# Two-layer gated attention over latent and context tokens with modulation

A Trainium2 kernel in Tile, and a series of changes to it. Each change is traced through the code, then its result is given.

The kernel runs two attention layers over 1024 latent and 256 context tokens, and its projections and output products are three F32R matmuls each on high and low parts (`mm3`). In `Attention.run` each step takes two key tiles: TensorE writes scores to PSUM, ScalarE writes their exponentials into a `p` tile, and two steps later `do_av` multiplies that tile by V. Row maxima are found ahead of the scores on VectorE and sent to `s["crow"]`; GpSimd adds the exponentials up in an `acp` tile, and groups 1 and 3 are first summed by VectorE into `acd`, in two halves that wait in `self.chunks`. `total_up` sums over partitions with matmuls by `twos`, after which the total is inverted, spread and multiplied onto the output. Semaphore waits are derived from the accesses in the order in which the code issues them, and `manual_schedule` keeps PE and DVE in that order within `run`.

## The inputs

The reference program's inputs, by name, type and shape:

~~~text
x: float32 [1, 1024, 1024]
c: float32 [1, 1024]
ctx: float32 [1, 256, 1024]
c_ctx: float32 [1024]
l0_w_mod: float32 [1024, 3072]
l0_b_mod: float32 [3072]
l0_norm: float32 [1024]
l0_w_in: float32 [1024, 2560]
l0_q_norm: float32 [64]
l0_k_norm: float32 [64]
l0_w_out: float32 [1024, 1024]
l1_w_mod: float32 [1024, 3072]
l1_b_mod: float32 [3072]
l1_norm: float32 [1024]
l1_w_in: float32 [1024, 1696]
l1_kv_a_norm: float32 [256]
l1_w_kv_b: float32 [256, 2048]
l1_q_a_norm: float32 [384]
l1_w_q_b: float32 [384, 1536]
l1_q_norm: float32 [96]
l1_k_nope_norm: float32 [64]
l1_k_rope_norm: float32 [32]
l1_w_out: float32 [1024, 1024]
~~~

## The kernel

This version passes the check below. Parts that the changes do not touch are left out, as marked.

~~~python
from contextlib import ExitStack
import numpy as np
import concourse.bass as bass
import concourse.tile as tile
from concourse import mybir
from concourse.masks import make_identity
from concourse._compat import with_exitstack
F32 = mybir.dt.float32
F32R = mybir.dt.float32r
BF16 = mybir.dt.bfloat16
AF = mybir.ActivationFunctionType
ALU = mybir.AluOpType
AX = mybir.AxisListType
PSUM = bass.MemoryType.PSUM
DRAM = bass.MemoryType.DRAM
P = 128
D = 1024
KT = D // P
NL = 1024
NC = 256
NT = NL + NC
TL = NL // P
TT = NT // P
EPS = 1e-6
def raw(ap):
    return ap.bitcast(F32)
@with_exitstack
def hybrid_kernel(ctx: ExitStack, tc: tile.TileContext, ins: dict, out: bass.AP):
# ... lines 29 to 32 left out
    const = ctx.enter_context(tc.tile_pool(name="const", bufs=1))
    dram = ctx.enter_context(tc.tile_pool(name="dram", bufs=1, space=DRAM))
    ring = ctx.enter_context(tc.tile_pool(name="ring", bufs=2))
    rawp = ctx.enter_context(tc.tile_pool(name="raw", bufs=3))
    sm_pool = ctx.enter_context(tc.tile_pool(name="sm", bufs=3))
    ident = const.tile([P, P], F32, name="ident")
    make_identity(nc, ident)
    mhalf = const.tile([P, 8], F32, name="mhalf")
    pool.memset(mhalf, -0.5)
    twos = const.tile([P, 32], F32, name="twos")
    pool.memset(twos, 2.0)
    x1d = dram.tile([NT, D], F32, name="x1d")
    gated = [dram.tile([2, D], F32, name=f"gated{i}") for i in range(2)]
    q0h = dram.tile([8, P, NT], F32, name="q0h")
    q0l = dram.tile([8, P, NT], F32, name="q0l")
    k0h = dram.tile([2, P, NT], F32, name="k0h")
    k0l = dram.tile([2, P, NT], F32, name="k0l")
    q1h = dram.tile([16, 96, NL], F32, name="q1h")
    q1l = dram.tile([16, 96, NL], F32, name="q1l")
    k1h = dram.tile([8, P, NT], F32, name="k1h")
    k1l = dram.tile([8, P, NT], F32, name="k1l")
    qad = dram.tile([2, 3, P, NL], F32, name="qad")
    kr1h = dram.tile([32, NT], F32, name="kr1h")
    kr1l = dram.tile([32, NT], F32, name="kr1l")
    vd = [dram.tile([n, TT, P, 256], F32, name=f"vd{n}") for n in (1, 4)]
    sgd = [dram.tile([8, P, NT], F32, name="sgd0"), dram.tile([8, P, NL], F32, name="sgd1")]
    od = [dram.tile([8, P, NT], F32, name="od0"), dram.tile([8, P, NL], F32, name="od1")]
    def in_order(engine):
        return tc.manual_schedule(engines={engine})
    def split(hi, lo, src):
        act.copy(hi, src)
        dve.tensor_sub(lo, src, raw(hi))
    def mm3(ps, lh, ll, rh, rl, ks, first=True, last=True, between=None):
        ks = list(ks)
        for i, k in enumerate(ks):
            pe.matmul(ps, lhsT=lh(k), rhs=rh(k), start=first and i == 0, stop=False)
            pe.matmul(ps, lhsT=lh(k), rhs=rl(k), start=False, stop=False)
            pe.matmul(ps, lhsT=ll(k), rhs=rh(k), start=False, stop=last and i == len(ks) - 1)
            if between is not None:
                between(i)
    def staged(items, *stages):
        items = list(items)
        held = {}
        for t in range(len(items) + len(stages) - 1):
            for j, stage in enumerate(stages):
                i = t - j
                if 0 <= i < len(items):
                    held[i] = stage(items[i], held.get(i))
    def later(item, held):
        return held
    def rstd_of(small, ss, n, tag):
        w = ss.shape[-1]
        ms = small.tile([P, w], F32, name=tag + "_ms", tag=tag + "_ms")
        dve.tensor_scalar(ms, ss, 1.0 / n, EPS, op0=ALU.mult, op1=ALU.add)
        rs = small.tile([P, w], F32, name=tag + "_rs", tag=tag + "_rs")
        pool.tensor_tensor(rs, ms, mhalf[:, :w], op=ALU.pow)
        return rs
    def ring_pair(dtype=F32R):
        a = ring.tile([P, 4096], dtype, name="wa", tag="wa")
        b = ring.tile([P, 4096], dtype, name="wb", tag="wb")
        return a, b
    lo_turn = [0]
    def sub_any(lo, a, b, share):
        lo_turn[0] += 1
        eng = dve if share and lo_turn[0] % share == 0 else pool
        eng.tensor_sub(lo, a, b)
    def load_weight(w, kt, c0, cols, share=2, slot=None, todo=None):
# ... lines 100 to 105 left out
        for k in range(0, kt, step):
            for c in range(0, cols, wid):
                n = min(step, kt - k)
                def piece(k=k, n=n, c=c):
                    r = rawp.tile([P, 1024], F32, name="wraw", tag="wraw")
                    rv = r[:, : n * wid].rearrange("p (k n) -> p k n", n=wid)
                    ks, cs = slice(k, k + n), slice(c, c + wid)
                    sp.dma_start(rv, src[:, ks, cs])
                    for j in range(n):
                        act.copy(wh[:, k + j, cs], rv[:, j, :])
                        sub_any(wl[:, k + j, cs], rv[:, j, :], raw(wh[:, k + j, cs]), share)
                if todo is None:
                    piece()
                else:
                    todo.append(piece)
        return wh, wl
    fold = const.tile([P, 2], F32, name="fold")
    colsT = const.tile([P, 2, 32], F32, name="colsT")
    A = [const.tile([P, KT, 2], F32, name=f"A{i}") for i in range(2)]
    Bv = [const.tile([P, KT, 2], F32, name=f"B{i}") for i in range(2)]
    def cond_setup(sb, ps):
        rows = sb.tile([P, 1024], F32, name="condrows", tag="xt")[:16, :P]
# ... lines 128 to 130 left out
        t = ps.tile([P, 512], F32, name="tp", tag="tp")[:, :16]
        pe.transpose(t, rows, ident[:16, :16])
        th = const.tile([P, 16], F32, name="condth")
        act.activation(th, t, AF.Tanh, scale=0.5)
        u = const.tile([P, 16], F32, name="condu")
        dve.scalar_tensor_tensor(u, th, 1.0, t, op0=ALU.add, op1=ALU.mult)
        dve.tensor_scalar(s32[:, :, 0:2], u.rearrange("p (j k) -> p k j", k=KT), 0.5, None, op0=ALU.mult)
    def cols_setup(sb, ps):
        rows = sb.tile([P, 1024], F32, name="colrows", tag="xt")[:64, :P]
        for l in range(2):
            sp.dma_start(rows[32 * l:32 * l + 24, :], ins[f"l{l}_b_mod"].rearrange("(a p) -> a p", p=P))
            sp.dma_start(rows[32 * l + 24:32 * l + 32, :], ins[f"l{l}_norm"].rearrange("(a p) -> a p", p=P))
        t = ps.tile([P, 512], F32, name="tp", tag="tp")[:, :64]
        pe.transpose(t, rows, ident[:64, :64])
        dve.tensor_copy(colsT, t.rearrange("p (l j) -> p l j", l=2))
    def mod_sections(which, pool_of, bufs, rowp, ps_mod, ps_tp, lag):
        plan = {}
        at_step = 0
        for l, sec, half in which:
# ... lines 150 to 152 left out
            for k in range(KT):
                def load(k=k, st=st, w=w, c0=sec * D + half * 512):
                    st[k] = pool_of.tile([P, 512], F32, name="mraw", tag="mraw", bufs=bufs)
                    sp.dma_start(st[k], w[k * P:(k + 1) * P, c0:c0 + 512])
                plan.setdefault(at_step, []).append(load)
                at_step += 1
                if k % 4 == 3:
                    def mult(ks=range(k - 3, k + 1), st=st):
                        if ks[0] == 0:
                            st["pm"] = ps_mod.tile([P, 512], F32, name="pm", tag="pm")
                        for q in ks:
                            c = 32 * (q % 4)
                            pe.matmul(st["pm"][c:c + 32, :], lhsT=s32[:, q, :], rhs=st.pop(q), start=q < 4, stop=q >= 4)
                    plan.setdefault(at_step - 1 + lag, []).append(mult)
            def rows(st=st, half=half):
                st["row"] = rowp.tile([P, 512], F32, name="modrow", tag="w512")
                (act.copy if half else dve.tensor_copy)(st["row"], st["pm"])
            def end(st=st, l=l, sec=sec, half=half, cs=cs):
                if sec == 2:
                    brow = rowp.tile([P, 512], F32, name="modbrow", tag="w512")[:2, :]
# ... lines 173 to 175 left out
                    pg = ps_tp.tile([P, 512], F32, name="tp", tag="tp")[:2, :]
# ... lines 177 to 180 left out
                t = ps_tp.tile([P, 512], F32, name="tp", tag="tp")
# ... lines 182 to 189 left out
                else:
                    nw = colsT[:, l, 24 + k0:24 + k0 + 4].unsqueeze(2).broadcast_to([P, 4, 2])
                    s1 = const.tile([P, 4, 2], F32, name="mods1", tag="mods1")
# ... lines 193 to 201 left out
    def drain(gen):
        for _ in gen:
            pass
    def norm_rows(xt, small):
        junk = small.tile([P, D], BF16, name="junk", tag="junk", bufs=1)
        ss = small.tile([P, 1], F32, name="xss", tag="xss")
        act.activation(junk, xt, AF.Square, accum_out=ss)
        rs = rstd_of(small, ss, D, "x")
        dve.tensor_scalar(xt, xt, rs, None, op0=ALU.mult)
    def modulate(l, pair, xs, hT, ps_tp, tmpp, share=2, k2s=range(KT // 2)):
        cond = 1 if pair == 4 else 0
        hh, hl = hT[cond]
        cs = slice(0, 256) if cond else slice(pair * 256, pair * 256 + 256)
        for k2 in k2s:
            t = ps_tp.tile([P, 512], F32, name="tp", tag="tp")
# ... lines 217 to 220 left out
            h = tmpp.tile([P, 512], F32, name="hmod", tag="w512")
# ... lines 222 to 229 left out
    def h_cols(hT, tt):
        hh, hl = hT[0 if tt < TL else 1]
        cs = slice((tt % TL) * P, (tt % TL + 1) * P)
        return (lambda k: hh[:, k, cs]), (lambda k: hl[:, k, cs])
    def alloc_hT(st, name, n):
        tiles = st.enter_context(tc.tile_pool(name=name, bufs=1, reuse_waits="tile"))
        return tiles.tile([P, KT, n], F32R, name="hh"), tiles.tile([P, KT, n], F32R, name="hl")
    def gate_slice(l, c, m, s0, n, w, hT, ps_mm, wk):
        hh, hl = hT[0 if s0 < NL else 1]
        hs = slice(s0 % NL, s0 % NL + n)
        ms = slice(m * P, (m + 1) * P)
        ps = ps_mm.tile([P, 512], F32, name="mm", tag="mm")
        mm3(ps[:, :n], lambda k: w[0][:, k, ms], lambda k: w[1][:, k, ms],
            lambda k: hh[:, k, hs], lambda k: hl[:, k, hs], range(KT))
        th = wk.tile([P, 512], F32, name="gth", tag="w512")
# ... lines 245 to 247 left out
    class Attention:
# ... lines 249 to 262 left out
        def open_early(self, st):
            l = self.l
            self.kp = st.enter_context(tc.tile_pool(name=f"kp{l}", bufs=self.ops["kbufs"], side="right", reuse_waits="tile"))
            self.qp = st.enter_context(tc.tile_pool(name=f"qp{l}", bufs=self.ops["qbufs"], side="right", reuse_waits="tile"))
            self.ps_m = st.enter_context(tc.tile_pool(name=f"psm{l}", bufs=1, space=PSUM, side="right", reuse_waits="tile"))
        def open_late(self, st, stp):
            l = self.l
            self.op = st.enter_context(tc.tile_pool(name=f"op{l}", bufs=3 - l, reuse_waits="tile"))
            if not l:
                self.qp2 = stp.enter_context(tc.tile_pool(name="qp0b", bufs=1, reuse_waits="tile"))
            self.vp = stp.enter_context(tc.tile_pool(name=f"vp{l}", bufs=1 + l, reuse_waits="tile"))
            self.pp = stp.enter_context(tc.tile_pool(name=f"pp{l}", bufs=4, reuse_waits="tile"))
            self.ap = stp.enter_context(tc.tile_pool(name=f"ap{l}", bufs=2, reuse_waits="tile"))
            self.rd = st.enter_context(tc.tile_pool(name=f"rd{l}", bufs=4, space=DRAM))
            self.ps_s = stp.enter_context(tc.tile_pool(name=f"pss{l}", bufs=2, space=PSUM, reuse_waits="tile"))
            self.ps_o = stp.enter_context(tc.tile_pool(name=f"pso{l}", bufs=2, space=PSUM, reuse_waits="tile"))
        def load_v(self, u):
            key, w = u["vg"], self.ops["vw"]
            if key not in self.vcache:
                v = self.vp.tile([P, TT, w], F32, name="v", tag="v")
                c0 = key[1]
                sp.dma_start(v, vd[self.l][key[0]].rearrange("t p n -> p t n")[:, :, c0:c0 + w])
                self.vcache[key] = v
            return self.vcache[key]
        def do_max(self, u, step):
            s = self.state[id(u)]
            kind, i = step
            m = self.ps_m.tile([P, 1024], F32, name="mx", tag="mx")
            if kind == "lat":
# ... lines 292 to 294 left out
                dve.reduce_max(s["mA"][:, i:i + 1], m, axis=AX.X)
            else:
                for n in range(4):
                    q = 4 * i + n
# ... lines 299 to 301 left out
        def do_shift(self, u):
            s = self.state[id(u)]
            parts = [s[m] for m in ("mA", "mB") if m in s]
            def turn():
                t = self.spare
                if t is None:
                    t = self.ps_m.tile([P, 1024], F32, name="mx", tag="mx")
                t = t[:8, 256:512]
                for i, m in enumerate(parts):
                    pe.transpose(t[:, i * P:(i + 1) * P], m, ident)
                r = self.sm.tile([8, P], F32R, name="crow", tag="crow")
                if len(parts) == 2:
                    dve.reduce_max(r, t.rearrange("p (a b) -> p b a", a=2), axis=AX.X)
                else:
                    dve.tensor_copy(r, t[:, :P])
                sp.dma_start(raw(s["crow"]), raw(r))
            self.later((2, turn))
        def start_unit(self):
            u = self.units[self.started]
            s = self.ops["load"](u, self)
            if u["kind"] == "lat":
                s["mA"] = self.sm.tile([P, 8], F32, name="mA", tag="mA")
            s["mB"] = self.sm.tile([P, 8], F32, name="mB", tag="mB")
            self.state[id(u)] = s
            if u["kind"] == "lat":
                self.todo += [(u, ("lat", i)) for i in range(8)]
            self.todo += [(u, ("ctx", 0)), (u, ("ctx", 1))]
            self.started += 1
        def maxima(self, upto, limit):
            while self.done < upto:
                if not self.todo and self.started < min(limit, len(self.units)):
                    self.start_unit()
                if not self.todo:
                    break
                u, m = self.todo.pop(0)
                self.done += 1
                self.do_max(u, m)
                if m == ("ctx", 1):
                    self.do_shift(u)
        def do_scores(self, u, kts):
            s = self.state[id(u)]
            p2 = self.pp.tile([P, 2, 1024], F32, name="p", tag="p")
            for a, kt in enumerate(kts):
                ps = self.ps_s.tile([P, 1024], F32, name="st", tag="st")
                prods = self.ops["scores"](s, kt)
                for j, (lh, rf) in enumerate(prods):
                    for n in range(2):
                        pe.matmul(ps[:, n * 512:(n + 1) * 512], lhsT=lh, rhs=rf(n),
                                  start=(j == 0), stop=(j == len(prods) - 1))
                act.activation(p2[:, a, :], ps, AF.Exp, scale=self.ops["scale"])
            self.add_up(u, kts, p2)
            return p2
        def add_up(self, u, kts, p2):
            s = self.state[id(u)]
            i = u["kts"].index(kts[0]) // 2
            end = len(u["kts"]) // 2 - 1
            both = [p2[:, a, :] for a in range(2)]
            parts = s.setdefault("parts", [])
            def add(b):
                a = s.get("sum")
                t = self.ap.tile([P, 1024], F32, name="acp", tag="acp") if len(parts) == 2 else a
                pool.tensor_add(t, a, b)
                s["sum"] = t
            def more(b):
                if not parts:
                    s["sum"] = b
                parts.append(b)
                if len(parts) > 1:
                    add(b)
            if i == end and u is self.last_lat and self.l:
                more(s.pop("acd"))
                s["total"] = [s["sum"]] + both
                return
            if i in (1, 3):
                t = self.ap.tile([P, 1024], F32, name="acd", tag="acd")
                def chunk(n):
                    ns = slice(n * 512, n * 512 + 512)
                    dve.reduce_sum(t[:, ns], p2.rearrange("p a n -> p n a")[:, ns, :], axis=AX.X)
                self.chunks += [lambda: chunk(0), lambda: chunk(1)]
                s["acd"] = t
                return
            for b in both:
                more(b)
            if "acd" in s:
                more(s.pop("acd"))
            if i == end:
                s["total"] = [s["sum"]]
        def chunk(self):
            if self.chunks:
                self.chunks.pop(0)()
        def do_av(self, u, group, p2):
            s = self.state[id(u)]
            kts = u["kts"]
            if group[0] == kts[0]:
                s["av"] = self.ps_o.tile([P, 512], F32, name="av", tag="av")
                s["v"] = self.load_v(u)
            for a, kt in enumerate(group):
                for n in range(2):
                    pe.matmul(s["av"][64 * n:64 * n + 64, :], lhsT=s["v"][:, kt, u["vc"]:u["vc"] + 64],
                              rhs=p2[:, a, n * 512:(n + 1) * 512], start=kt == kts[0], stop=kt == kts[-1])
            if group[-1] == kts[-1]:
                self.finish(u)
                self.spare = s["av"]
        def later(self, *stages):
            for gap, fn in stages:
                self.deferred.append((self.step + gap, fn))
        def run_deferred(self, upto):
            due = sorted((d for d in self.deferred if d[0] <= upto), key=lambda d: d[0])
            self.deferred = [d for d in self.deferred if d[0] > upto]
            for d in due:
                d[1]()
        def finish(self, u):
            l, op, sm = self.l, self.op, self.sm
            s = self.state.pop(id(u))
            lat = u["kind"] == "lat"
            o = op.tile([P, 512], F32, name="os", tag="os")
            act.copy(o, s["av"])
            rb = op.tile([P, 512], F32, name="rb", tag="rb")
            sg = op.tile([P, 512], F32, name="sg", tag="sg")
            def parts(dst):
                if lat:
                    r = slice(64 * u["par"], 64 * u["par"] + 64)
                    return [(slice(64 * n, 64 * n + 64), dst[u["pair"], r, 512 * n:512 * n + 512], lambda t: t)
                            for n in range(2)]
                g = u["g"]
                return [(slice(0, P), dst[2 * g:2 * g + 2, :, NL:].rearrange("a p n -> p a n"),
                         lambda t: t.rearrange("p (a n) -> p a n", a=2))]
            for rows, src, view in parts(sgd[l]):
                sp.dma_start(view(sg[rows, :]), src)
            rrow = self.rd.tile([2, 512], F32, name="rrow", tag="rrow")
            cs = sm.tile([P, 8], F32, name="cs", tag="cs")
            def total_up():
                t = s["av"]
                for i, part in enumerate(s["total"]):
                    for q in range(4):
                        pe.matmul(t[32 * q:32 * q + 32, :256], lhsT=twos, rhs=part[:, q * 256:q * 256 + 256],
                                  start=i == 0, stop=i == len(s["total"]) - 1)
                act.copy(rb[:, :256], t[:, :256])
                for q in range(4):
                    sp.dma_start(cs[32 * q:32 * q + 32, :], rb[32 * q:32 * q + 1, :256])
            def invert():
                cr = sm.tile([P, 8], F32, name="cr", tag="cr")
                dve.reciprocal(cr, cs)
                sp.dma_start(rrow.rearrange("o (a b) -> (o a) b", b=8), cr)
            def spread():
                for n in range(2):
                    sp.dma_start(rb[64 * n:64 * n + 64, :], rrow[n:n + 1, :].broadcast_to([64, 512]))
            def scale():
                pool.tensor_mul(rb, rb, sg)
                pool.tensor_mul(o, o, rb)
            def store():
                for rows, dst, view in parts(od[l]):
                    sp.dma_start(dst, view(o[rows, :]))
            self.later((2, total_up), (4, invert), (6, spread), (8, scale), (10, store))
        def run(self, lead, ahead, extra, tail):
            held = []
            base = self.step
            pairs = [(t, u, u["kts"][i:i + 2]) for t, u in enumerate(self.units) for i in range(0, len(u["kts"]), 2)]
            with tc.manual_schedule(engines={mybir.EngineType.PE, mybir.EngineType.DVE}):
                for t, u, kts in pairs:
                    if kts[0] == u["kts"][0]:
                        for v in self.units[t:t + 2]:
                            self.load_v(v)
                        while self.started < min(t + 1 + ahead, len(self.units)):
                            self.start_unit()
                    self.maxima(self.step - base + 1 + lead, t + 1 + ahead)
                    self.chunk()
                    self.run_deferred(self.step)
                    if len(held) == 2:
                        self.do_av(*held.pop(0))
                    self.maxima(self.step - base + 2 + lead, t + 1 + ahead)
                    self.chunk()
                    held.append((u, kts, self.do_scores(u, kts)))
                    if extra and (self.step - base) % 4 == 2:
                        extra.pop(0)()
                    self.step += 2
                while self.chunks:
                    self.chunk()
                tail()
                for h in held:
# ... lines 482 to 485 left out
        def flush(self):
            self.run_deferred(1 << 30)
    def fetch_o(l, tt, r, ks):
        cs = slice(tt * P, (tt + 1) * P)
        sp.dma_start(r.rearrange("p (k n) -> p k n", n=P)[:, ks, :], od[l][ks, :, cs].rearrange("k p n -> p k n"))
    def fetch_first(l, n):
        rs = [rawp.tile([P, D], F32, name="oraw", tag="wraw") for _ in range(n)]
        for tt, r in enumerate(rs):
            fetch_o(l, tt, r, slice(0, KT - 1))
        return rs
    def out_proj(l, ws, resid, sink, nt, op, xp, gp, ps_y, first, started, by_half):
        gb = {}
        together = len(first)
        def load(tt):
            oh = op.tile([P, KT, P], F32R, name="oh", tag="oh")
            ol = op.tile([P, KT, P], F32R, name="ol", tag="ol")
            xt = xp.tile([P, D], F32, name="xt", tag="xt")
            ys = [ps_y.tile([P, 512], F32, name="y", tag="mm") for _ in range(2)]
            return oh, ol, xt, ys
        def load_x(tt, t):
            cond = 0 if tt < TL else 1
            if cond not in gb:
                gb[cond] = gp.tile([P, D], F32, name="gb", tag="gb")
                sp.dma_start(gb[cond], gated[l][cond:cond + 1, :].broadcast_to([P, D]))
            sp.dma_start(t[2], resid(tt))
        def split_o(t, r, ks):
            oh, ol = t[:2]
            rv = r.rearrange("p (k n) -> p k n", n=P)[:, ks, :]
            act.copy(oh[:, ks, :], rv)
            dve.tensor_sub(ol[:, ks, :], rv, raw(oh[:, ks, :]))
        def mult(t, ks, first, last):
            oh, ol, xt, ys = t
            for n in range(2):
                wh, wl = ws[n]
                mm3(ys[n], lambda k: oh[:, k, :], lambda k: ol[:, k, :],
                    lambda k: wh[:, k, :], lambda k: wl[:, k, :], ks, first, last)
        def add(tt, t):
            oh, ol, xt, ys = t
            cond = 0 if tt < TL else 1
            for n in range(2):
                ns = slice(n * 512, (n + 1) * 512)
                yt = op.tile([P, 512], F32, name="yt", tag="yt")
                dve.tensor_mul(yt, ys[n], gb[cond][:, ns])
                (dve if n else pool).tensor_add(xt[:, ns], xt[:, ns], yt)
                if tt == nt - 1 and by_half:
                    sink(tt, xt, ns)
            if not (tt == nt - 1 and by_half):
                sink(tt, xt)
# ... lines 534 to 547 left out
        for tt in range(together, nt):
            t = load(tt)
            r = rawp.tile([P, D], F32, name="oraw", tag="wraw")
# ... lines 551 to 558 left out
    ps_mm = stP.enter_context(tc.tile_pool(name="psmm0", bufs=3, space=PSUM, reuse_waits="tile"))
    stT = ExitStack()
    ps_tp = stT.enter_context(tc.tile_pool(name="pstp0", bufs=3, space=PSUM, reuse_waits="tile"))
    ps_mod = stT.enter_context(tc.tile_pool(name="psmod0", bufs=2, space=PSUM, reuse_waits="tile"))
    right = dict(side="right", reuse_waits="tile")
    s32 = stT.enter_context(tc.tile_pool(name="conds", bufs=1, **right)).tile([P, KT, 32], F32, name="s32")
    pool.memset(s32, 0.0)
    stR = ExitStack()
    xp = stR.enter_context(tc.tile_pool(name="xp0", bufs=4, **right))
    wk = stR.enter_context(tc.tile_pool(name="wk0", bufs=5, **right))
    small = stR.enter_context(tc.tile_pool(name="sml0", bufs=3, **right))
    xs_all = {}
    def load_pair(pair):
        xs_all[pair] = []
        for j in range(2):
            tt = 2 * pair + j
            xt = xp.tile([P, D], F32, name="xt", tag="xt")
            src = x_in[tt * P:(tt + 1) * P, :] if tt < TL else ctx_in[(tt - TL) * P:(tt - TL + 1) * P, :]
            sp.dma_start(xt, src)
            norm_rows(xt, small)
            xs_all[pair].append(xt)
    def proj_part(ps, tt, w, cols, ks, first, last, between=None):
        lh, ll = h_cols(hT, tt)
        mm3(ps[:, :cols], lh, ll, lambda k: w[0][:, k, :], lambda k: w[1][:, k, :], ks, first, last, between)
    lat = st0.enter_context(tc.tile_pool(name="hlat0", bufs=1, reuse_waits="tile"))
    hT = [(lat.tile([P, KT, NL], F32R, name="hh"), lat.tile([P, KT, NL], F32R, name="hl")), None]
    begun = {}
    with tc.tile_pool(name="modw", bufs=1, reuse_waits="tile") as mp:
        gen = mod_sections(((0, 0, 0), (0, 1, 0), (0, 0, 1), (0, 1, 1)), mp, 12, wk, ps_mod, ps_tp, 0)
        with in_order(mybir.EngineType.PE):
            cond_setup(xp, ps_tp)
            for _ in range(KT - 1):
# ... lines 591 to 601 left out
        for tt in range(2):
            begun[tt] = ps_mm.tile([P, 512], F32, name="mm", tag="mm")
# ... lines 604 to 606 left out
        begun[2] = ps_mm.tile([P, 512], F32, name="mm", tag="mm")
        proj_part(begun[2], 2, wkv, 512, range(4), True, False)
        drain(gen)
    cxt = st0.enter_context(tc.tile_pool(name="hctx0", bufs=1, reuse_waits="tile"))
    hT[1] = (cxt.tile([P, KT, NC], F32R, name="hhc"), cxt.tile([P, KT, NC], F32R, name="hlc"))
    for pair in range(2):
        modulate(0, pair, xs_all[pair], hT, ps_tp, wk, 1, range(2, 4))
    tab = stR.enter_context(tc.tile_pool(name="tab0", bufs=1, **right))
    sg2 = stR.enter_context(tc.tile_pool(name="stg0", bufs=2, **right))
    def rope_gain(nm, tp_):
        cw = tp_.tile([P, TL, 64], F32, name=f"cw_{nm}")
        sw = tp_.tile([P, TL, 64], F32, name=f"sw_{nm}")
        w = tp_.tile([P, 64], F32, name=f"w_{nm}")
# ... lines 620 to 631 left out
    def head_norm(ps, nh, tt, tabset):
        cw, sw, w = tabset
        n = nh * 64
        sq = wk.tile([P, 512], F32, name="sq", tag="w512")
        act.activation(sq[:, :n], ps, AF.Square)
        ss = small.tile([P, 8], F32, name="hss", tag="hss")
# ... lines 638 to 640 left out
        t1 = wk.tile([P, 512], F32, name="t1", tag="w512")
        t1v = t1[:, :n].rearrange("p (h d) -> p h d", d=64)
        if tt < TL:
            dve.tensor_tensor(t1v, pv, cw[:, tt, :].unsqueeze(1).broadcast_to([P, nh, 64]), op=ALU.mult)
            t2 = wk.tile([P, 512], F32, name="t2", tag="w512")
# ... lines 646 to 651 left out
            pool.tensor_add(t1[:, :n], t1[:, :n], t2[:, :n])
        else:
            dve.tensor_tensor(t1v, pv, w.unsqueeze(1).broadcast_to([P, nh, 64]), op=ALU.mult)
        dve.tensor_tensor(t1v, t1v, rs.unsqueeze(2).broadcast_to([P, nh, 64]), op=ALU.mult)
        return t1
    def head_store(qn, nh, tt, dst_h, dst_l, pair0):
        tp = ps_tp.tile([P, 512], F32, name="tp", tag="tp")
# ... lines 659 to 661 left out
        th = sg2.tile([P, 4, P], F32R, name="th", tag="th")
        tl = sg2.tile([P, 4, P], F32R, name="tl", tag="tl")
# ... lines 664 to 667 left out
    def proj_tile(tt, w, cols, between=None):
        part = begun.pop(tt, None)
        ps = ps_mm.tile([P, 512], F32, name="mm", tag="mm") if part is None else part
        proj_part(ps, tt, w, cols, range(KT) if part is None else range(4, KT), part is None, True, between)
        return ps
    def kv_stage(tt, _):
# ... lines 674 to 677 left out
        v = wk.tile([P, 512], F32, name="v0", tag="w512")
# ... lines 679 to 687 left out
    tabs["q"] = rope_gain("q", stR.enter_context(tc.tile_pool(name="tabq0", bufs=1, **right)))
    wk = stR.enter_context(tc.tile_pool(name="wk0q", bufs=6, **right))
    sg2 = stR.enter_context(tc.tile_pool(name="stg0q", bufs=2, **right))
    small = stR.enter_context(tc.tile_pool(name="sml0q", bufs=3, **right))
    mp = stR.enter_context(tc.tile_pool(name="modw2", bufs=1, **right))
    mods = mod_sections([(l, sec, n) for l, sec in ((0, 2), (1, 0), (1, 1), (1, 2)) for n in range(2)], mp, 8, wk,
                        ps_mod, ps_tp, 2)
    def q_chunk(c, w):
        def first(tt, _):
            ps = proj_tile(tt, w, 512, lambda k: k % 2 and (c or tt >= 3) and next(mods, None))
            return head_norm(ps, 8, tt, tabs["q"])
        staged(range(TT), first, lambda tt, qn: head_store(qn, 8, tt, q0h, q0l, 4 * c))
# ... lines 700 to 707 left out
    def l0_load(u, at):
# ... lines 709 to 712 left out
        if g not in at.kcache:
            KA = kp.tile([P, NT], F32R, name="KA", tag="KA")
            KB = kp.tile([65, NT], F32R, name="KB", tag="KB")
# ... lines 716 to 720 left out
        KA, KB = at.kcache[g]["KA"], at.kcache[g]["KB"]
        qp = at.qp if at.started % 4 < 3 else at.qp2
        QA = qp.tile([P, NL], F32R, name="QA", tag="QA")
        QB = qp.tile([65, NL], F32R, name="QB", tag="QB")
        if lat:
# ... lines 726 to 729 left out
            sp.dma_start(raw(QB[0:64, :]), q0l[h // 2, r, :NL])
        else:
            for par in range(2):
                r = slice(64 * par, 64 * par + 64)
# ... lines 734 to 740 left out
    def l0_scores(s, kt):
        ks = slice(kt * P, (kt + 1) * P)
        return [(s["KA"][:, ks], lambda n: s["QA"][:, n * 512:(n + 1) * 512]),
                (s["KB"][:, ks], lambda n: s["QB"][:, n * 512:(n + 1) * 512])]
# ... lines 745 to 755 left out
    def gate_path(l, c, w, hT, nt, ps_mm, wk):
        for m in range(4):
            for s0 in range(0, nt, 512):
                gate_slice(l, c, m, s0, min(512, nt - s0), w, hT, ps_mm, wk)
    at = Attention(0, units, dict(scale=0.125, load=l0_load, scores=l0_scores, kbufs=2, qbufs=3, vw=256))
    stE = ExitStack()
    with tc.tile_pool(name="wkg0a", bufs=4, **right) as wkg:
# ... lines 763 to 765 left out
    with tc.tile_pool(name="wkg0b", bufs=2, **right) as wkg:
# ... lines 767 to 787 left out
    ps_mm = stP.enter_context(tc.tile_pool(name="psmm1", bufs=4, **rpsum))
    ps_tp = stT.enter_context(tc.tile_pool(name="pstp1", bufs=4, **rpsum))
    with ExitStack() as st:
        xp = st.enter_context(tc.tile_pool(name="xpp0", bufs=4, **right))
        gp = st.enter_context(tc.tile_pool(name="gp0", bufs=1, **right))
        wk = st.enter_context(tc.tile_pool(name="wk1a", bufs=3, **right))
        small = st.enter_context(tc.tile_pool(name="sml1a", bufs=3, **right))
        stO = ExitStack()
        op = stO.enter_context(tc.tile_pool(name="opp0", bufs=3, **right))
        hold = []
        hT1 = []
        def flush(upto):
            while len(hold) >= upto and hold:
                pair, xs = hold.pop(0)
                modulate(1, pair, xs, hT1, ps_tp, wk)
        xs_of = {}
        def sink0(tt, xt):
            if tt < TL:
                sp.dma_start(x1d[tt * P:(tt + 1) * P, :], xt)
            norm_rows(xt, small)
            xs_of.setdefault(tt // 2, []).append(xt)
            if tt % 2 == 0:
                flush(1)
            else:
                hold.append((tt // 2, xs_of[tt // 2]))
        def started0():
            at.flush()
            stL.close()
            hT1.append(alloc_hT(stl, "hlat1", NL))
        def resid0(tt):
            return x_in[tt * P:(tt + 1) * P, :] if tt < TL else ctx_in[(tt - TL) * P:(tt - TL + 1) * P, :]
# ... lines 819 to 823 left out
    def proj1(tt, w, cols):
        ps = ps_mm.tile([P, 512], F32, name="mm", tag="mm")
        lh, ll = h_cols(hT, tt)
        mm3(ps[:, :cols], lh, ll, lambda k: w[0][:, k, :], lambda k: w[1][:, k, :], range(KT))
        return ps
    def bcast(tab, name, n):
        t = tab.tile([P, n], F32, name="bc_" + name)
        sp.dma_start(t, ins[name].rearrange("(o d) -> o d", o=1).broadcast_to([P, n]))
        return t
    def rope_tables(tab):
        cosB = tab.tile([P, TL, 32], F32, name="cosB")
        sinB = tab.tile([P, TL, 32], F32, name="sinB")
        sp.dma_start(cosB, ins["rope_cos1"].rearrange("(t p) d -> p t d", p=P))
        sp.dma_start(sinB, ins["rope_sin1"].rearrange("(t p) d -> p t d", p=P))
        return cosB, sinB
    stQ = ExitStack()
    qtab = stQ.enter_context(tc.tile_pool(name="tab1b", bufs=1, **right))
# ... lines 841 to 843 left out
    with ExitStack() as st:
        tab = st.enter_context(tc.tile_pool(name="tab1a", bufs=1, **right))
        wk = st.enter_context(tc.tile_pool(name="wk1b", bufs=6, **right))
        sg2 = st.enter_context(tc.tile_pool(name="stg1a", bufs=2, **right))
        latp = st.enter_context(tc.tile_pool(name="latp1a", bufs=4, **right))
        small = st.enter_context(tc.tile_pool(name="sml1b", bufs=3, **right))
        w_kva = bcast(tab, "l1_kv_a_norm", 256)
        w_kr = bcast(tab, "l1_k_rope_norm", 32)
        w_kn = tab.tile([P, 1], F32, name="w_kn")
# ... lines 853 to 857 left out
        def kv_compress(tt, _):
            ps = proj1(tt, wkvr, 288)
            ss = small.tile([P, 2], F32, name="kvss", tag="kvss")
            sq = wk.tile([P, 512], F32, name="sq", tag="w512")
            act.activation(sq[:, :256], ps[:, :256], AF.Square, accum_out=ss[:, 0:1])
            act.activation(sq[:, 256:288], ps[:, 256:288], AF.Square, accum_out=ss[:, 1:2])
            ms = small.tile([P, 2], F32, name="kvms", tag="kvms")
            dve.tensor_scalar(ms[:, 0:1], ss[:, 0:1], 1.0 / 256, EPS, op0=ALU.mult, op1=ALU.add)
            dve.tensor_scalar(ms[:, 1:2], ss[:, 1:2], 1.0 / 32, EPS, op0=ALU.mult, op1=ALU.add)
            rs = small.tile([P, 2], F32, name="kvrs", tag="kvrs")
            pool.tensor_tensor(rs, ms, mhalf[:, :2], op=ALU.pow)
            kn = wk.tile([P, 512], F32, name="kvn", tag="w512")
            dve.scalar_tensor_tensor(kn[:, :256], ps[:, :256], rs[:, 0:1], w_kva, op0=ALU.mult, op1=ALU.mult)
            dve.scalar_tensor_tensor(kn[:, 256:288], ps[:, 256:288], rs[:, 1:2], w_kr, op0=ALU.mult, op1=ALU.mult)
            if tt < TL:
                r_ = kn[:, 256:288]
                t2 = small.tile([P, 2, 2, 8], F32, name="krt2", tag="krt2")
# ... lines 875 to 878 left out
                t3 = small.tile([P, 32], F32, name="krt3", tag="krt3")
# ... lines 880 to 882 left out
        def kv_latent(tt, kn):
            cs = slice(tt * P, (tt + 1) * P)
            tp = ps_tp.tile([P, 512], F32, name="tp", tag="tp")
# ... lines 886 to 888 left out
            kvh = latp.tile([P, 2, P], F32R, name="kvh", tag="lat_h")
            kvl = latp.tile([P, 2, P], F32R, name="kvl", tag="lat_l")
            split(kvh, kvl, tp[:, :256].rearrange("p (a n) -> p a n", a=2))
            a = small.tile([32, P], F32R, name="krh", tag="krh", bufs=2)
            b = small.tile([32, P], F32R, name="krl", tag="krl", bufs=2)
# ... lines 894 to 897 left out
        def scale_k(kn, psk, rs):
            dve.tensor_tensor(kn.rearrange("p (h d) -> p h d", d=64), psk.rearrange("p (h d) -> p h d", d=64),
                              rs.unsqueeze(2).broadcast_to([P, 8, 64]), op=ALU.mult)
        def kv_expand(tt, kv):
            kvh, kvl = kv
            held, todo = [], []
            for g2 in range(2):
                hs = slice(8 * g2, 8 * g2 + 8)
                psk = ps_mm.tile([P, 512], F32, name="mmk", tag="mm")
                mm3(psk, lambda k: kvh[:, k, :], lambda k: kvl[:, k, :],
                    lambda k: wkv_v[0][:, k, hs, 0, :], lambda k: wkv_v[1][:, k, hs, 0, :], range(2))
                psv = ps_mm.tile([P, 512], F32, name="mmv", tag="mm")
                mm3(psv, lambda k: kvh[:, k, :], lambda k: kvl[:, k, :],
                    lambda k: wkv_v[0][:, k, hs, 1, :], lambda k: wkv_v[1][:, k, hs, 1, :], range(2))
                sq = wk.tile([P, 512], F32, name="sq", tag="w512")
                act.activation(sq, psk, AF.Square)
                ss = small.tile([P, 8], F32, name="kss", tag="kss")
# ... lines 915 to 918 left out
                v = sg2.tile([P, 512], F32, name="v1", tag="v1")
                act.copy(v, psv)
                sp.dma_start(vd[1][2 * g2:2 * g2 + 2, tt].rearrange("g p n -> p g n"), v.rearrange("p (g n) -> p g n", g=2))
                kn = wk.tile([P, 512], F32, name="kn", tag="w512")
# ... lines 923 to 926 left out
        def kv_store(tt, held):
            cs = slice(tt * P, (tt + 1) * P)
            for g2 in range(2):
                kn = held[g2]
                tp = ps_tp.tile([P, 512], F32, name="tp", tag="tp")
                for j in range(4):
                    pe.transpose(tp[:, j * P:(j + 1) * P], kn[:, j * P:(j + 1) * P], ident)
                th = sg2.tile([P, 4, P], F32R, name="th", tag="th")
                tl = sg2.tile([P, 4, P], F32R, name="tl", tag="tl")
# ... lines 936 to 943 left out
    def l1_load(u, at):
# ... lines 945 to 947 left out
        KH = kp.tile([97, NT], F32R, name="KH", tag="KH")
        KL = kp.tile([96, NT], F32R, name="KL", tag="KL")
        QH = qp.tile([97, NL], F32R, name="QH", tag="QH")
        QL = qp.tile([96, NL], F32R, name="QL", tag="QL")
# ... lines 952 to 959 left out
    def l1_scores(s, kt):
        ks = slice(kt * P, (kt + 1) * P)
        return [(s["KH"][0:96, ks], lambda n: s["QL"][:, n * 512:(n + 1) * 512]),
                (s["KL"][:, ks], lambda n: s["QH"][0:96, n * 512:(n + 1) * 512]),
                (s["KH"][:, ks], lambda n: s["QH"][:, n * 512:(n + 1) * 512])]
# ... lines 965 to 973 left out
    with ExitStack() as st:
        wk = st.enter_context(tc.tile_pool(name="wk1c", bufs=8, **right))
        sg2 = st.enter_context(tc.tile_pool(name="stg1b", bufs=2, **right))
        latp = st.enter_context(tc.tile_pool(name="latp1b", bufs=3, **right))
        wqp = st.enter_context(tc.tile_pool(name="wqp", bufs=1, **right))
        small = st.enter_context(tc.tile_pool(name="sml1c", bufs=3, **right))
        tab = st.enter_context(tc.tile_pool(name="tab1c", bufs=1, **right))
        cwq = tab.tile([P, TL, 96], F32, name="cwq")
        swq = tab.tile([P, TL, 32], F32, name="swq")
# ... lines 983 to 991 left out
        def q_compress(tt, _):
            ps = proj1(tt, wqa, 384)
            ss = small.tile([P, 1], F32, name="qass", tag="qass")
            sq = wk.tile([P, 512], F32, name="sq", tag="w512")
            act.activation(sq[:, :384], ps[:, :384], AF.Square, accum_out=ss)
            rs = rstd_of(small, ss, 384, "qa")
            qn = wk.tile([P, 512], F32, name="qan", tag="w512")
            dve.scalar_tensor_tensor(qn[:, :384], ps[:, :384], rs, w_qa, op0=ALU.mult, op1=ALU.mult)
            return qn
        def q_latent(tt, qn):
            cs = slice(tt * P, (tt + 1) * P)
            tp = ps_tp.tile([P, 512], F32, name="tp", tag="tp")
            for j in range(3):
                pe.transpose(tp[:, j * P:(j + 1) * P], qn[:, j * P:(j + 1) * P], ident)
            qah = latp.tile([P, 3, P], F32R, name="qah", tag="qah")
            qal = latp.tile([P, 3, P], F32R, name="qal", tag="qal")
# ... lines 1008 to 1011 left out
        def q_fetch(tt, _):
            cs = slice(tt * P, (tt + 1) * P)
            qah = latp.tile([P, 3, P], F32R, name="qah", tag="qah")
            qal = latp.tile([P, 3, P], F32R, name="qal", tag="qal")
            sp.dma_start(raw(qah), qad[0, :, :, cs].rearrange("a p n -> p a n"))
            sp.dma_start(raw(qal), qad[1, :, :, cs].rearrange("a p n -> p a n"))
            return qah, qal
        def q_expand(tt, c, w, lat):
            qah, qal = lat
            held = []
            for q4 in range(2):
                ns = slice(384 * q4, 384 * q4 + 384)
                ps = ps_mm.tile([P, 512], F32, name="mm", tag="mm")
                mm3(ps[:, :384], lambda k: qah[:, k, :], lambda k: qal[:, k, :],
                    lambda k: w[0][:, k, ns], lambda k: w[1][:, k, ns], range(3))
                sq = wk.tile([P, 512], F32, name="sq", tag="w512")
                act.activation(sq[:, :384], ps[:, :384], AF.Square)
                ss = small.tile([P, 4], F32, name="qss", tag="qss")
# ... lines 1030 to 1032 left out
                t1 = wk.tile([P, 512], F32, name="t1", tag="w512")
                t1v = t1[:, :384].rearrange("p (h d) -> p h d", d=96)
                dve.tensor_tensor(t1v, pv, cwq[:, tt, :].unsqueeze(1).broadcast_to([P, 4, 96]), op=ALU.mult)
                t2 = small.tile([P, 4, 2, 2, 8], F32, name="qt2", tag="qt2")
# ... lines 1037 to 1045 left out
        def q_store(tt, c, held):
            cs = slice(tt * P, (tt + 1) * P)
            for q4 in range(2):
                h0 = 8 * c + 4 * q4
                tp = ps_tp.tile([P, 512], F32, name="tp", tag="tp")
                for j in range(4):
                    pe.transpose(tp[:96, j * P:(j + 1) * P], held[q4][:, j * 96:(j + 1) * 96], ident)
                th = sg2.tile([P, 4, P], F32R, name="th", tag="th")
                tl = sg2.tile([P, 4, P], F32R, name="tl", tag="tl")
# ... lines 1055 to 1057 left out
        wqb = [load_weight(ins["l1_w_q_b"], 3, 0, 768,
                           slot=[wqp.tile([P, 2304], F32R, name=n) for n in ("wqa1", "wqb1")])]
        wg = load_weight(w_in1, KT, 672, 512)
        slices = [(m, s0) for m in range(4) for s0 in (0, 512)]
        def expand(c):
            return lambda tt, lat: q_expand(tt, c, wqb[c], lat)
        def store(c):
            return lambda tt, held: q_store(tt, c, held)
        def gate(plan):
            def fn(tt, held):
                for _ in range(plan[tt]):
                    gate_slice(1, 0, *todo_g.pop(0), 512, wg, hT, ps_mm, wk)
                return held
            return fn
# ... lines 1072 to 1079 left out
    with tc.tile_pool(name="wkg1", bufs=4, **right) as wkg:
# ... lines 1081 to 1097 left out
    with ExitStack() as st:
        op = st.enter_context(tc.tile_pool(name="opp1", bufs=4, **right))
        xp = st.enter_context(tc.tile_pool(name="xpp1", bufs=3, **right))
        gp = st.enter_context(tc.tile_pool(name="gp1", bufs=1, **right))
        ps_y = st.enter_context(tc.tile_pool(name="psy1", bufs=6, **rpsum))
        def sink1(tt, xt, ns=slice(0, D)):
            sp.dma_start(out[0, tt * P:(tt + 1) * P, ns], xt[:, ns])
        def started1():
            at.flush()
            stL.close()
        out_proj(1, wo, lambda tt: x1d[tt * P:(tt + 1) * P, :], sink1, TL, op, xp, gp, ps_y, first, started1, True)
_INS = ["x", "c", "ctx", "c_ctx", "l0_w_mod", "l0_b_mod", "l0_norm", "l0_w_in", "l0_q_norm", "l0_k_norm", "l0_w_out",
        "l1_w_mod", "l1_b_mod", "l1_norm", "l1_w_in", "l1_kv_a_norm", "l1_w_kv_b", "l1_q_a_norm", "l1_w_q_b",
        "l1_q_norm", "l1_k_nope_norm", "l1_k_rope_norm", "l1_w_out"]
def _rope(rot_dim):
    f = np.float32
    row = np.repeat(np.arange(NL // 64, dtype=f), 64)
    col = np.tile(np.arange(64, dtype=f), NL // 64)
# ... lines 1116 to 1121 left out
def kernel(**inputs):
# ... lines 1123 to 1129 left out
    for name, a in feed.items():
        arrays[f"in_{name}"] = a
        aps[name] = nc.dram_tensor(f"in_{name}", a.shape, mybir.dt.from_np(a.dtype), kind="ExternalInput").ap()
    out = nc.dram_tensor("out_0", (1, NL, D), F32, kind="ExternalOutput").ap()
# ... lines 1134 to 1138 left out
~~~

## The check

Each version is built for the chip and then run in the instruction-level simulator with its race detector on. The run must end, and the outputs must be finite and agree with the reference within bounds. A version can fail by a data race (a PSUM bank conflict among them), a semaphore race, a deadlock, NaN or inf, wrong values, a read of memory that it has not written, or a refusal by the build. The simulator fills memory that was never written with NaN and refuses most reads of bytes that still belong to an earlier tile. Tile gives a tile its slot at its first write; tiles of one tag take their slots in the order in which the code first writes them, while other ready work may be reordered; a deadlock over slots is found when the kernel is built.

## Change 1, to the kernel above

~~~diff
--- before.py
+++ after.py
@@ -369,8 +369,7 @@
                 if len(parts) > 1:
                     add(b)
             if i == end and u is self.last_lat and self.l:
-                more(s.pop("acd"))
-                s["total"] = [s["sum"]] + both
+                s["total"] = [s["sum"], s["acd"]] + both
                 return
             if i in (1, 3):
                 t = self.ap.tile([P, 1024], F32, name="acd", tag="acd")
@@ -457,7 +456,7 @@
             held = []
             base = self.step
             pairs = [(t, u, u["kts"][i:i + 2]) for t, u in enumerate(self.units) for i in range(0, len(u["kts"]), 2)]
-            with tc.manual_schedule(engines={mybir.EngineType.PE, mybir.EngineType.DVE}):
+            with in_order(mybir.EngineType.PE):
                 for t, u, kts in pairs:
                     if kts[0] == u["kts"][0]:
                         for v in self.units[t:t + 2]:
@@ -465,7 +464,6 @@
                         while self.started < min(t + 1 + ahead, len(self.units)):
                             self.start_unit()
                     self.maxima(self.step - base + 1 + lead, t + 1 + ahead)
-                    self.chunk()
                     self.run_deferred(self.step)
                     if len(held) == 2:
                         self.do_av(*held.pop(0))
~~~

For `last_lat` in layer 1 `acd` goes into `s["total"]` unadded, `manual_schedule` over PE and DVE becomes `in_order` on PE alone, and the first `self.chunk()` of each step goes. Two things are to be checked: whether `total_up` sums every key group of `last_lat` exactly once, and whether both halves of `acd` are written before any `more(s.pop("acd"))` issues its `pool.tensor_add`.

With `TT` = 10 key tiles a latent unit has five groups and `end` = 4. Groups 0 and 2 go through `more`, group 1 joins them as the `acd` popped at `i` = 2, group 3 is the `acd` left in the state, and `both` is group 4. `[s["sum"], s["acd"]] + both` names each group once, so the list covers the keys.

At `i` = 1, `self.chunks += [lambda: chunk(0), lambda: chunk(1)]` queues two halves of 512 columns. A step of `run` now has one `self.chunk()`, ahead of `do_scores`. In the step of group 2 it issues `chunk(0)`; then `add_up` passes the tile to `more`, and `pool.tensor_add(t, a, b)` reads all 1024 columns. `chunk(1)` is issued only in the step of group 3.

Waits follow issue order in the code, so nothing puts a write of columns 512 to 1023 before that read. The first `acd` tile, in layer 0, is read while half its slot still holds an earlier tile's bytes. A chip would add those stale bytes to the denominator.

Verdict: it reads memory that it has not written, or goes out of bounds.

Result: the version read memory that it had not written, or went out of bounds.

~~~text
RuntimeError: Attempt to read data for sbuf tensor acd_3482 (id: 542) accessed memory that's potentially conflicting with
  - hlc_443 (line 609, id: 91)
~~~

## Change 2, to the kernel above

~~~diff
--- before.py
+++ after.py
@@ -359,7 +359,7 @@
             parts = s.setdefault("parts", [])
             def add(b):
                 a = s.get("sum")
-                t = self.ap.tile([P, 1024], F32, name="acp", tag="acp") if len(parts) == 2 else a
+                t = self.ap.tile([P, 1024], F32, name="acp", tag="acp") if len(parts) < 2 else a
                 pool.tensor_add(t, a, b)
                 s["sum"] = t
             def more(b):
~~~

The condition in `add` under which a new `acp` tile is taken changes from `len(parts) == 2` to `len(parts) < 2`. Two things are to be checked: whether the destination `t` of `pool.tensor_add` is never a slice of `p2` that `do_av` has still to read, and whether each `p` slot is free again when `do_scores` first writes the tile that takes it next.

`more` calls `add(b)` only under `if len(parts) > 1:`, so inside `add` the list already has at least two entries and `len(parts) < 2` is never true. No `acp` tile is made, and `t = a`, which for the first addition is `both[0]`, that is `p2[:, 0, :]` of group 0. `pool.tensor_add(t, a, b)` therefore overwrites the exponentials of key tile `kts[0]` with the sum of those of `kts[0]` and `kts[1]`.

`do_av` for group 0 is issued two steps later and uses `p2[:, a, ...]` as `rhs`. Its matmul is ordered after the earlier write, so V of `kts[0]` is multiplied by the sum of two key tiles' exponentials. The denominator is still the true total, so the output is wrong for every unit.

`pp` has four slots. Group 0's tile stays held as the running sum until `total_up`. When group 4 is written, groups 0, 2 and 3 hold at most three, since group 1's reductions and `do_av` were issued earlier. A slot comes free, and the run ends with finite but wrong output.

Verdict: it gives wrong values.

Result: the version gave wrong values.

~~~text
output 0 (1, 1024, 1024): relative error 8.142e-01 (under 2e-2 is asked for); farthest at (0, 318, 401): -215.7672576904297 for 53.65660095214844
~~~

## Change 3, to the kernel above

~~~diff
--- before.py
+++ after.py
@@ -457,7 +457,7 @@
             held = []
             base = self.step
             pairs = [(t, u, u["kts"][i:i + 2]) for t, u in enumerate(self.units) for i in range(0, len(u["kts"]), 2)]
-            with tc.manual_schedule(engines={mybir.EngineType.PE, mybir.EngineType.DVE}):
+            with in_order(mybir.EngineType.PE):
                 for t, u, kts in pairs:
                     if kts[0] == u["kts"][0]:
                         for v in self.units[t:t + 2]:
@@ -465,7 +465,6 @@
                         while self.started < min(t + 1 + ahead, len(self.units)):
                             self.start_unit()
                     self.maxima(self.step - base + 1 + lead, t + 1 + ahead)
-                    self.chunk()
                     self.run_deferred(self.step)
                     if len(held) == 2:
                         self.do_av(*held.pop(0))
~~~

The scheduling context in `run` changes from `manual_schedule` over PE and DVE to `in_order` on PE, and the first of the two `self.chunk()` calls per step is removed. Two things are to be checked: whether DVE work stays correctly ordered against its readers without a manual schedule, and whether both `chunk` halves of `acd` are issued before `add_up` passes that tile to `more`.

`chunk` writes `acd` with `dve.reduce_sum`, and `pool.tensor_add` or a PE transpose reads what DVE produces. Dependencies are recorded from tile accesses as the code issues them, and the semaphore waits between a tile's writers and its readers come from that record. Freeing DVE from the manual order lets only independent DVE instructions change places, so each reader still waits for the writers issued before it.

Which writers come before is set by the code. At `i` = 1, `add_up` queues `chunk(0)` for columns 0 to 511 and `chunk(1)` for columns 512 to 1023. The step of group 2 has one `self.chunk()` left, which issues `chunk(0)`. `do_scores` follows, and at `i` = 2 `if "acd" in s:` hands the tile to `more`, whose `pool.tensor_add(t, a, b)` reads all 1024 columns. `chunk(1)` is issued one step later.

In the first latent unit of layer 0 the upper half has had no write and its bytes still belong to an earlier tile. The `more(s.pop("acd"))` of `last_lat` has the same shortfall but comes much later. A chip would sum stale bytes.

Verdict: it reads memory that it has not written, or goes out of bounds.

Result: the version read memory that it had not written, or went out of bounds.

~~~text
RuntimeError: Attempt to read data for sbuf tensor acd_3482 (id: 542) accessed memory that's potentially conflicting with
  - hlc_443 (line 610, id: 91)
~~~

## Change 4, to the kernel above

~~~diff
--- before.py
+++ after.py
@@ -369,10 +369,9 @@
                 if len(parts) > 1:
                     add(b)
             if i == end and u is self.last_lat and self.l:
-                more(s.pop("acd"))
                 s["total"] = [s["sum"]] + both
                 return
-            if i in (1, 3):
+            if i in (7,):
                 t = self.ap.tile([P, 1024], F32, name="acd", tag="acd")
                 def chunk(n):
                     ns = slice(n * 512, n * 512 + 512)
~~~

The groups summed by DVE into `acd` change from `i in (1, 3)` to `i in (7,)`, and the `last_lat` branch no longer adds `acd`. Two things are to be checked: whether every group before the last reaches `s["sum"]` for each unit's number of `kts`, and whether the `p` slots are released in time with `pool.tensor_add` reading the groups that `reduce_sum` read.

`i` is `u["kts"].index(kts[0]) // 2`, and with `TT` = 10 key tiles it is at most 4, so `if i in (7,):` is never true and `self.chunks` stays empty. In `last_lat` of layer 1, groups 0 to 3 run `for b in both: more(b)`: eight slices, the first kept as `s["sum"]`, the second opening the `acp` tile, six added in place. `[s["sum"]] + both` adds group 4's two slices. Every other unit runs the same loop up to `i == end`, so its `s["sum"]` holds all its groups. No line pops an `acd` that was not made.

`pp` has four slots. A `p` tile is read by `pool.tensor_add`, issued in its own step, and by `do_av`, issued two steps later ahead of that step's `do_scores`. When group g is written, both readers of group g-4 were issued at least two steps before, so the activation waits only for earlier work. GpSimd writes `acp`, never a `p` tile, because `len(parts) == 2` still opens it. Group 4 of `last_lat` is read by `total_up` in place of `pool.tensor_add`, as it was before the change.

Verdict: it passes the check.

Result: the version passed the check.

## Change 5, to the kernel above

~~~diff
--- before.py
+++ after.py
@@ -369,8 +369,7 @@
                 if len(parts) > 1:
                     add(b)
             if i == end and u is self.last_lat and self.l:
-                more(s.pop("acd"))
-                s["total"] = [s["sum"]] + both
+                s["total"] = [s["sum"], s["acd"]] + both
                 return
             if i in (1, 3):
                 t = self.ap.tile([P, 1024], F32, name="acd", tag="acd")
~~~

For `last_lat` in layer 1, `acd` is no longer added into the running sum but becomes a separate entry of `s["total"]`, read by the matmuls of `total_up`. Two things are to be checked: whether both `chunk` halves of that `acd` are written before `total_up` reads them, and whether the `start` and `stop` flags in `total_up` accumulate all four entries exactly once.

Group 3 of `last_lat` appends two lambdas to `self.chunks` inside its `do_scores`. The two calls of the group 2 step have already taken the pair of group 1, so the queue holds just these two. The step of group 4 calls `self.chunk()` twice before its own `do_scores`, which issues `chunk(0)` and `chunk(1)`, all 1024 columns. `total_up` is queued only by `finish`, which `do_av` calls after group 4, so its matmuls are issued later and wait for both DVE writes. The tag `acd` has two slots, and group 1's tile was last read at `i` = 2.

`s["total"]` has four entries: the sum of groups 0, 1 and 2, `acd` for group 3, and two slices of group 4. `start=i == 0` is set on the first entry and `stop` on the fourth. For each `q` the output is `t[32 * q:32 * q + 32, :256]`, one quadrant. The Trainium skill's page "PSUM — Partial Sum Buffer" states that a first matmul clears the written-bits of its bank in the quadrants it writes only. The four sums are therefore independent, and each adds every group once.

Verdict: it passes the check.

Result: the version passed the check.
